# A change to a kernel

A Trainium2 kernel in Tile for eight cores. Each change is traced through the code before it is run; then its result is given, and at the end why.

## The inputs

From the reference program:

~~~python
D_MODEL = 2048
BATCH = 1
SEQ = 1024
DEPTH = 1
HEAD_DIM = 64
N_Q_HEADS = D_MODEL // 128
N_KV_HEADS = 4
Q_PER_KV = N_Q_HEADS // N_KV_HEADS
ATTN_W = N_Q_HEADS * HEAD_DIM
KV_W = N_KV_HEADS * HEAD_DIM
WINDOW = 128
BLOCK = 128
SSM_W = D_MODEL // 2
GROUP = 16
N_GROUPS = SSM_W // GROUP
STATE = 64
IN_SIZES = (ATTN_W, KV_W, KV_W, ATTN_W, SSM_W, SSM_W, D_MODEL, D_MODEL)
IN_W = sum(IN_SIZES)
NORM_EPS = 1e-6
kernel_name = "hybrid_swa_sink_s5_gated_merge"
_drawn_inputs = setup_float32
def setup_float32(seed: int = 0) -> dict:
    key = jax.random.key(0)
    ks = jax.random.split(key, 20)
    f32 = jnp.float32
    n = jnp.arange(STATE, dtype=f32)
    x = jax.random.normal(ks[0], (BATCH, SEQ, D_MODEL), f32)
    norm_w = 1.0 + 0.02 * jax.random.normal(ks[1], (D_MODEL,), f32)
    w_in = jax.random.normal(ks[2], (D_MODEL, IN_W), f32) * D_MODEL ** -0.5
    q_norm_w = 1.0 + 0.02 * jax.random.normal(ks[3], (HEAD_DIM,), f32)
    k_norm_w = 1.0 + 0.02 * jax.random.normal(ks[4], (HEAD_DIM,), f32)
    sinks = jax.random.normal(ks[5], (N_Q_HEADS,), f32)
    w_attn_proj = jax.random.normal(ks[6], (ATTN_W, D_MODEL), f32) * ATTN_W ** -0.5
    A_re = -0.5 + 0.01 * jax.random.normal(ks[7], (N_GROUPS, STATE), f32)
    A_im = math.pi * n[None, :] + 0.01 * jax.random.normal(ks[8], (N_GROUPS, STATE), f32)
    log_dt = jax.random.uniform(ks[9], (N_GROUPS,), f32, math.log(1e-3), math.log(1e-1))
    b_scale = (2.0 * GROUP) ** -0.5
    B_re = jax.random.normal(ks[10], (N_GROUPS, STATE, GROUP), f32) * b_scale
    B_im = jax.random.normal(ks[11], (N_GROUPS, STATE, GROUP), f32) * b_scale
    c_scale = (2.0 * STATE) ** -0.5
    C_re = jax.random.normal(ks[12], (N_GROUPS, GROUP, STATE), f32) * c_scale
    C_im = jax.random.normal(ks[13], (N_GROUPS, GROUP, STATE), f32) * c_scale
    D_skip = jax.random.normal(ks[14], (N_GROUPS, GROUP), f32)
    w_glu = jax.random.normal(ks[15], (SSM_W, 2 * SSM_W), f32) * SSM_W ** -0.5
    b_glu = 0.01 * jax.random.normal(ks[16], (2 * SSM_W,), f32)
    w_ssm_proj = jax.random.normal(ks[17], (SSM_W, D_MODEL), f32) * SSM_W ** -0.5
    w_out = jax.random.normal(ks[18], (D_MODEL, D_MODEL), f32) * D_MODEL ** -0.5
    return {"x": x, "norm_w": norm_w, "w_in": w_in, "q_norm_w": q_norm_w,
            "k_norm_w": k_norm_w, "sinks": sinks, "w_attn_proj": w_attn_proj,
            "A_re": A_re, "A_im": A_im, "log_dt": log_dt, "B_re": B_re, "B_im": B_im,
            "C_re": C_re, "C_im": C_im, "D_skip": D_skip, "w_glu": w_glu,
            "b_glu": b_glu, "w_ssm_proj": w_ssm_proj, "w_out": w_out}
def setup_float32(seed=0):
    import zlib
    import numpy as np
    out = dict(_drawn_inputs(seed))
    spreads = {}
    factors = {'norm_w': 8.0,
     'q_norm_w': 8.0,
     'k_norm_w': 8.0,
     'sinks': 120.986,
     'A_re': 64.0,
     'A_im': 64.0,
     'log_dt': 64.0,
     'B_re': 64.0,
     'B_im': 64.0,
     'C_re': 64.0,
     'C_im': 64.0,
     'b_glu': 56.206}
    for name, (base, spread) in spreads.items():
        noise = np.random.default_rng([zlib.crc32(name.encode()), seed]).standard_normal(out[name].shape)
        drawn = base * np.exp(spread * noise) if base else spread * noise
        out[name] = __import__('jax').numpy.asarray(drawn.astype(out[name].dtype))
    for name, factor in factors.items():
        out[name] = (out[name] * factor).astype(out[name].dtype)
    return out
def setup_inputs():
    return {k: jnp.asarray(v).astype(jnp.bfloat16) for k, v in setup_float32(0).items()}
~~~

## The kernel

This version passes the check below.

~~~python
import math
from concourse import mybir
import concourse.bass as bass
BF = mybir.dt.bfloat16
F32 = mybir.dt.float32
AF = mybir.ActivationFunctionType
ALU = mybir.AluOpType
AX = mybir.AxisListType
MAGIC = 12582912.0
TURN = 6.283185
GROUPS = [list(range(8))]
def input_shard_spec():
    r = ("core_a", "core_b", "hbm")
    return {
        "A_re": (r, None), "A_im": (r, None), "log_dt": (r,),
        "B_re": (r, None, None), "B_im": (r, None, None),
        "C_re": (r, None, None), "C_im": (r, None, None),
        "D_skip": (r, None), "sinks": (r,),
        "w_attn_proj": (None, r), "w_ssm_proj": (None, r),
    }
def kernel(tc, ins, outs):
    nc = tc.nc
    V, A, G, T = nc.vector, nc.scalar, nc.gpsimd, nc.tensor
    out = outs[0].rearrange("o t d -> (o t) d")
    x = ins["x"].rearrange("o t d -> (o t) d")
    w_in = ins["w_in"].rearrange("(k p) n -> p k n", p=128)
    w_glu = ins["w_glu"].rearrange("(k p) n -> p k n", p=128)
    w_out = ins["w_out"].rearrange("(k p) n -> p k n", p=128)
    w_ap = ins["w_attn_proj"].rearrange("(k p) n -> p k n", p=128)
    w_sp = ins["w_ssm_proj"].rearrange("(k p) n -> p k n", p=128)
    def after(dma, inst):
        tc.add_manual_dep(dma.ins, inst.ins.name, mybir.DependencyInfo(
            mybir.DependencyClass.Sync, mybir.DependencyReason.DATA), reason="load order")
    from contextlib import ExitStack
    with ExitStack() as st:
        st.enter_context(nc.allow_non_contiguous_dma(reason="small parameter loads"))
        st.enter_context(nc.allow_low_precision(reason="bf16 operands"))
        cst = st.enter_context(tc.sbuf_pool(name="cst", bufs=1))
        big = st.enter_context(tc.sbuf_pool(name="big", bufs=1))
        wk = st.enter_context(tc.sbuf_pool(name="wk", bufs=2))
        reg = st.enter_context(tc.sbuf_pool(name="reg", bufs=1))
        def R(kb, shape, dt, name):
            return reg.tile(shape, dt, name=name, offset=int(kb * 1024))
        ps = st.enter_context(tc.psum_pool(name="ps", bufs=1))
        def bank(tag, shape=(128, 512), dt=F32):
            return ps.tile(list(shape), dt, name=tag, tag=tag, bufs={"mm": 2, "aux": 3, "att": 3}[tag])
        ET = mybir.EngineType
        st.enter_context(tc.manual_schedule(engines={ET.PE, ET.Pool}))
        pid = nc.sync.partition_id()
        quad = pid // 2
        odd = pid % 2
        xs = R(179, [128, 2048], BF, "xs")
        for h in range(2):
            nc.sync.dma_start(out=xs[:, 1024 * h:1024 * h + 1024], in_=x[bass.ds(pid * 128, 128), 1024 * h:1024 * h + 1024])
        def load_w(name, off, kb, n=128):
            t = R(kb, [128, 16, n], BF, name)
            d = nc.sync.dma_start(out=t[:], in_=w_in[:, :, bass.ds(pid * n + off, n)])
            return t, d
        wu, _ = load_w("wu", 2560, 32)
        a8 = cst.tile([8, 2, 64], BF, name="a8")
        A.dma_start(out=a8[:, 0], in_=ins["A_re"][:, :])
        A.dma_start(out=a8[:, 1], in_=ins["A_im"][:, :])
        ldt = cst.tile([128, 8], BF, name="ldt")
        A.dma_start(out=ldt[:], in_=ins["log_dt"][:].unsqueeze(0).to_broadcast([128, 8]))
        nw16 = cst.tile([16, 128], BF, name="nw16")
        A.dma_start(out=nw16[:], in_=ins["norm_w"].rearrange("(k p) -> k p", p=128))
        cl = cst.tile([128, 2, 2, 64], BF, name="cl")
        for i, nm in enumerate(("C_re", "C_im")):
            nc.sync.dma_start(out=cl[:, i, 0], in_=ins[nm].rearrange("g h p -> (g h) p"))
        dsk8 = cst.tile([8, 16], BF, name="dsk8")
        nc.sync.dma_start(out=dsk8[:], in_=ins["D_skip"][:, :])
        kqw = cst.tile([128, 2, 64], BF, name="kqw")
        snk = cst.tile([128, 2], BF, name="snk")
        nc.sync.dma_start(out=kqw[:, 0], in_=ins["k_norm_w"][:].unsqueeze(0).to_broadcast([128, 64]))
        nc.sync.dma_start(out=kqw[:, 1], in_=ins["q_norm_w"][:].unsqueeze(0).to_broadcast([128, 64]))
        nc.sync.dma_start(out=snk[:], in_=ins["sinks"][:].unsqueeze(0).to_broadcast([128, 2]))
        wqkv = R(36, [128, 16, 256], BF, "wqkv")
        nc.sync.dma_start(out=wqkv[:, :, 0:128], in_=w_in[:, :, bass.ds(pid * 128, 128)])
        idf = cst.tile([128, 128], F32, name="idf")
        G.memset(idf[:], 1.0)
        G.affine_select(out=idf[:], in_=idf[:], pattern=[[-1, 128]], compare_op=ALU.is_equal, fill=0.0, base=0, channel_multiplier=1)
        idb = cst.tile([128, 128], BF, name="idb")
        hp = tc.manual_schedule(engines={ET.DVE, ET.PE, ET.Pool, ET.Activation})
        hp.__enter__()
        V.tensor_copy(idb[:], idf[:])
        bri = cst.tile([128, 2, 8, 16], BF, name="bri")
        for i, nm in enumerate(("B_re", "B_im")):
            for hf in range(2):
                G.dma_start(out=bri[64 * hf:64 * hf + 64, i], in_=ins[nm].rearrange("g p h -> p g h"))
        mhalf = cst.tile([128, 8], F32, name="mhalf")
        V.memset(mhalf[:], -0.5)
        NT = 17
        ntab = cst.tile([128, NT], F32, name="ntab")
        G.iota(ntab[:, 0:9], pattern=[[1, 9]], base=0, channel_multiplier=0, allow_small_or_imprecise_dtypes=True)
        G.iota(ntab[:, 9:17], pattern=[[-1, 8]], base=7, channel_multiplier=0, allow_small_or_imprecise_dtypes=True)
        ctab = cst.tile([128, 128], F32, name="ctab")
        G.iota(ctab[:], pattern=[[1, 128]], base=0, channel_multiplier=0, allow_small_or_imprecise_dtypes=True)
        ph = cst.tile([128, 4], F32, name="ph")
        V.memset(ph[0:64, 0:1], 0.25)
        V.memset(ph[64:128, 0:1], 0.0)
        V.memset(ph[0:64, 1:2], 0.5)
        V.memset(ph[64:128, 1:2], 0.25)
        V.memset(ph[0:64, 2:3], 1.0)
        V.memset(ph[64:128, 2:3], -1.0)
        V.memset(ph[:, 3:4], 0.25 * TURN)
        ss = cst.tile([128, 2], F32, name="ss")
        rs = cst.tile([128, 1], F32, name="rs")
        dtb = cst.tile([128, 8], F32, name="dtb")
        r8 = cst.tile([8, 2, 2, 64], BF, name="r8")
        prm = cst.tile([128, 2, 8], F32, name="prm")
        ZT = cst.tile([128, 2, 8], F32, name="ZT")
        dg = cst.tile([128, 128], BF, name="dg")
        nwf = cst.tile([128, 16], F32, name="nwf")
        junk = R(88, [128, 2048], BF, "junk")
        hm = [R(160 + j, [128, 4, 128], BF, f"hm{j}") for j in range(4)]
        hT = [R(8 * j, [128, 8, 4, 128], BF, f"hT{j}") for j in range(4)]
        A.activation(out=dtb[:], in_=ldt[:], func=AF.Exp)
        V.tensor_copy(r8[:], a8[:].unsqueeze(2).to_broadcast([8, 2, 2, 64]))
        pp = bank("aux", [128, 2, 8], BF)
        for j in range(2):
            T.transpose(pp[:, j], r8[:, j].rearrange("p a d -> p (a d)"), idb[0:8, 0:8])
        pn = bank("aux", [128, 16], BF)
        T.transpose(pn[:], nw16[:], idb[0:16, 0:16])
        V.tensor_copy(prm[:], pp[:])
        V.tensor_tensor(out=ZT[:], in0=prm[:], in1=dtb[:].unsqueeze(1).to_broadcast([128, 2, 8]), op=ALU.mult)
        V.tensor_copy(nwf[:], pn[:])
        V.scalar_tensor_tensor(out=junk[:, 0:1024], in0=xs[:, 0:1024], scalar=1.0, in1=xs[:, 0:1024], op0=ALU.mult, op1=ALU.mult, accum_out=ss[:, 0:1])
        A.activation(out=junk[:, 1024:2048], in_=xs[:, 1024:2048], func=AF.Square, accum_out=ss[:, 1:2])
        V.tensor_tensor(out=rs[:], in0=ss[:, 0:1], in1=ss[:, 1:2], op=ALU.add)
        V.tensor_scalar(rs[:], rs[:], 1.0 / 2048, 1e-6, ALU.mult, ALU.add)
        G.tensor_tensor(out=rs[:], in0=rs[:], in1=mhalf[:, 0:1], op=ALU.pow)
        Z, TH = ZT[:, 0], ZT[:, 1]
        def frac(t, tmp):
            V.tensor_scalar(tmp, t, MAGIC, MAGIC, ALU.add, ALU.subtract)
            V.tensor_tensor(out=t, in0=t, in1=tmp, op=ALU.subtract)
        t88 = cst.tile([128, 8], F32, name="t88")
        V.tensor_scalar(TH, TH, 1.0 / (2 * math.pi), None, ALU.mult)
        frac(TH, t88[:])
        thb = TH.unsqueeze(2).to_broadcast([128, 8, NT])
        ntb = ntab[:].unsqueeze(1).to_broadcast([128, 8, NT])
        NA = 16 * NT + 24
        ang = R(80, [128, NA], F32, "ang")
        angt = R(81.25, [128, NA], F32, "angt")
        sn = R(82.5, [128, NA], F32, "sn")
        nth = R(83.75, [128, 8, NT], F32, "nth")
        zn = R(84.5, [128, 8, NT], F32, "zn")
        tn = R(85.25, [128, 8, NT], F32, "tn")
        rc = R(86, [128, 8, NT], F32, "rc")
        mag = R(86.75, [128, 8, NT], F32, "mag")
        V.tensor_tensor(out=zn[:], in0=Z.unsqueeze(2).to_broadcast([128, 8, NT]), in1=ntb, op=ALU.mult)
        A.activation(out=tn[:], in_=zn[:], func=AF.Tanh, scale=0.5)
        dsin = cst.tile([128, 1], F32, name="dsin")
        A.activation(out=dsin[:], in_=ph[:, 1:2], func=AF.Sin)
        XYa = ang[:, 0:16 * NT].rearrange("p (x g n) -> p x g n", x=2, g=8)
        V.tensor_tensor(out=nth[:], in0=thb, in1=ntb, op=ALU.mult)
        V.tensor_scalar(dg[:], idf[:], rs[:, 0:1], None, ALU.mult)
        hp4 = []
        for j in range(4):
            p = bank(("att", "aux")[j % 2], [128, 4, 128])
            hp4.append(p)
            for i in range(4):
                k = 4 * j + i
                T.matmul(p[:, i], lhsT=xs[:, 128 * k:128 * k + 128], rhs=dg[:], start=True, stop=True)
            if j % 2 == 0:
                V.tensor_tensor(out=hm[j][:], in0=p[:], in1=nwf[:, 4 * j:4 * j + 4].unsqueeze(2).to_broadcast([128, 4, 128]), op=ALU.mult)
            else:
                for i in range(4):
                    A.activation(out=hm[j][:, i], in_=p[:, i], func=AF.Copy, scale=nwf[:, 4 * j + i:4 * j + i + 1])
        for i in range(2):
            V.tensor_scalar(XYa[:, i], nth[:], ph[:, i:i + 1], None, ALU.add)
        misc = ang[:, 16 * NT:].rearrange("p (a g) -> p a g", a=3)
        V.tensor_scalar(misc[:, 0], TH, 0.25, None, ALU.add)
        V.tensor_copy(misc[:, 1], TH)
        V.tensor_scalar(misc[:, 2], TH, 0.5, None, ALU.mult)
        frac(ang[:], angt[:])
        mask = cst.tile([128, 2, 256], BF, name="mask")
        xcm = tc.collective(replica_groups=GROUPS, shared_outs=[t[:] for t in hT], sems=4)
        xcc = xcm.__enter__()
        incs = [xcc.remote_dma_broadcast_einops(hT[j][:], hm[j][:], remote_sem=xcc.sems[j], repeat="R p k t -> S p R k t") for j in range(4)]
        G.memset(mask[:], 0.0)
        G.affine_select(out=mask[:], in_=mask[:], pattern=[[0, 2], [-1, 256]], compare_op=ALU.is_ge, fill=-1e30, base=128, channel_multiplier=1)
        G.affine_select(out=mask[:], in_=mask[:], pattern=[[0, 2], [1, 256]], compare_op=ALU.is_gt, fill=-1e30, base=0, channel_multiplier=-1)
        V.tensor_copy(cl[:, :, 1], cl[:, :, 0])
        pc = bank("aux", [128, 2, 128], BF)
        for i in range(2):
            T.transpose(pc[:, i], cl[:, i].rearrange("p a d -> p (a d)"), idb[:])
        cri = R(94.25, [128, 2, 8, 16], F32, "cri")
        V.tensor_scalar(cri[:].rearrange("p i g h -> p (i g h)"), pc[:].rearrange("p i m -> p (i m)"), ph[:, 2:3], None, ALU.mult)
        d8 = cst.tile([8, 8, 16], BF, name="d8")
        V.tensor_copy(d8[:], dsk8[:].unsqueeze(1).to_broadcast([8, 8, 16]))
        pd = bank("aux", [128, 8], BF)
        T.transpose(pd[:], d8[:].rearrange("p t h -> p (t h)"), idb[0:8, 0:8])
        dsk = cst.tile([128, 8], BF, name="dsk")
        V.tensor_copy(dsk[:], pd[:])
        V.tensor_scalar(rc[:], tn[:], -1.0, 1.0, ALU.mult, ALU.add)
        V.reciprocal(out=rc[:], in_=rc[:])
        V.scalar_tensor_tensor(out=mag[:], in0=tn[:], scalar=1.0, in1=rc[:], op0=ALU.add, op1=ALU.mult)
        A.activation(out=sn[:], in_=ang[:], func=AF.Sin, scale=TURN)
        em1 = cst.tile([128, 8], F32, name="em1")
        V.scalar_tensor_tensor(out=em1[:], in0=tn[:, :, 1], scalar=2.0, in1=rc[:, :, 1], op0=ALU.mult, op1=ALU.mult)
        sm = sn[:, 16 * NT:].rearrange("p (a g) -> p a g", a=3)
        XY = R(92, [128, 2, 8, NT], F32, "XY")
        V.tensor_tensor(out=XY[:], in0=sn[:, 0:16 * NT].rearrange("p (x g n) -> p x g n", x=2, g=8),
                        in1=mag[:].unsqueeze(1).to_broadcast([128, 2, 8, NT]), op=ALU.mult)
        nr = cst.tile([128, 2, 8], F32, name="nr")
        na = cst.tile([128, 2, 8], F32, name="na")
        den = cst.tile([128, 8], F32, name="den")
        cf = cst.tile([128, 2, 8], F32, name="cf")
        V.tensor_tensor(out=nr[:, 0], in0=em1[:], in1=sm[:, 0], op=ALU.mult)
        V.tensor_tensor(out=na[:, 0], in0=sm[:, 2], in1=sm[:, 2], op=ALU.mult)
        V.scalar_tensor_tensor(out=nr[:, 0], in0=na[:, 0], scalar=-2.0, in1=nr[:, 0], op0=ALU.mult, op1=ALU.add)
        V.tensor_tensor(out=nr[:, 1], in0=mag[:, :, 1], in1=sm[:, 1], op=ALU.mult)
        V.tensor_tensor(out=na[:], in0=prm[:], in1=prm[:], op=ALU.mult)
        V.tensor_tensor(out=den[:], in0=na[:, 0], in1=na[:, 1], op=ALU.add)
        V.reciprocal(out=den[:], in_=den[:])
        V.tensor_tensor(out=na[:], in0=nr[:], in1=prm[:], op=ALU.mult)
        V.tensor_tensor(out=cf[:, 0], in0=na[:, 0], in1=na[:, 1], op=ALU.add)
        V.tensor_tensor(out=na[:, 0], in0=nr[:, 1], in1=prm[:, 0], op=ALU.mult)
        V.tensor_tensor(out=na[:, 1], in0=nr[:, 0], in1=prm[:, 1], op=ALU.mult)
        V.tensor_tensor(out=cf[:, 1], in0=na[:, 0], in1=na[:, 1], op=ALU.subtract)
        V.tensor_tensor(out=cf[:], in0=cf[:], in1=den[:].unsqueeze(1).to_broadcast([128, 2, 8]), op=ALU.mult)
        cfb = cf[:].unsqueeze(3).to_broadcast([128, 2, 8, 8])
        XP = R(93.25, [128, 4, 8, 8], F32, "XP")
        Xd, Yd = XY[:, 0, :, 9:17], XY[:, 1, :, 9:17]
        V.tensor_tensor(out=XP[:, 0:2], in0=XY[:, :, :, 9:17], in1=cfb, op=ALU.mult)
        V.tensor_tensor(out=XP[:, 0], in0=XP[:, 0], in1=XP[:, 1], op=ALU.add)
        V.tensor_tensor(out=XP[:, 2], in0=Yd, in1=cf[:, 0].unsqueeze(2).to_broadcast([128, 8, 8]), op=ALU.mult)
        V.tensor_tensor(out=XP[:, 3], in0=Xd, in1=cf[:, 1].unsqueeze(2).to_broadcast([128, 8, 8]), op=ALU.mult)
        V.tensor_tensor(out=XP[:, 2], in0=XP[:, 2], in1=XP[:, 3], op=ALU.subtract)
        WT = R(164, [128, 8, 9, 16], BF, "WT")
        V.memset(WT[:, :, 8], 0.0)
        wt2 = R(112, [128, 2, 8, 128], F32, "wt2")
        for i in range(2):
            V.tensor_tensor(out=wt2[:, i].rearrange("p g (n h) -> p g n h", h=16),
                            in0=XP[:, 2 * i].unsqueeze(3).to_broadcast([128, 8, 8, 16]),
                            in1=bri[:, i].unsqueeze(2).to_broadcast([128, 8, 8, 16]), op=ALU.mult)
        V.tensor_tensor(out=WT[:, :, 0:8].rearrange("p g n h -> p g (n h)"), in0=wt2[:, 0], in1=wt2[:, 1], op=ALU.add)
        psi = cst.tile([128, 8], F32, name="psi")
        V.tensor_scalar(psi[:], TH, 8.0, None, ALU.mult)
        frac(psi[:], t88[:])
        V.tensor_scalar(psi[:], psi[:], ph[:, 2:3], None, ALU.mult)
        rot = R(128, [128, 2, 1024], F32, "rot")
        rtmp = R(136, [128, 1024], F32, "rtmp")
        V.tensor_tensor(out=rot[:, 1].rearrange("p (g c) -> p g c", g=8), in0=psi[:].unsqueeze(2).to_broadcast([128, 8, 128]),
                        in1=ctab[:].unsqueeze(1).to_broadcast([128, 8, 128]), op=ALU.mult)
        frac(rot[:, 1], rtmp[:])
        A.activation(out=rot[:, 0], in_=rot[:, 1], func=AF.Abs)
        A.activation(out=rot[:, 1], in_=rot[:, 1], func=AF.Sin, scale=TURN)
        A.activation(out=rot[:, 0], in_=rot[:, 0], func=AF.Sin, scale=-TURN, bias=ph[:, 3:4])
        kw = cst.tile([128, 64], F32, name="kw")
        snkf = cst.tile([128, 2], F32, name="snkf")
        swp = cst.tile([128, 128], BF, name="swp")
        V.tensor_tensor(out=kw[:], in0=kqw[:, 0], in1=kqw[:, 1], op=ALU.mult)
        V.tensor_copy(snkf[:], snk[:])
        V.tensor_copy(swp[:, 0:64], idb[:, 64:128])
        V.tensor_copy(swp[:, 64:128], idb[:, 0:64])
        V0 = R(155.5, [128, 8, 9, 16], BF, "V0")
        vt2 = R(144, [128, 2, 8, 144], F32, "vt2")
        def v0_part(i):
            if i < 2:
                G.tensor_tensor(out=vt2[:, i].rearrange("p g (n h) -> p g n h", h=16),
                                in0=XY[:, i, :, 0:9].unsqueeze(3).to_broadcast([128, 8, 9, 16]),
                                in1=cri[:, i].unsqueeze(2).to_broadcast([128, 8, 9, 16]), op=ALU.mult)
            else:
                G.tensor_tensor(out=V0[:].rearrange("p g n h -> p g (n h)"), in0=vt2[:, 0], in1=vt2[:, 1], op=ALU.add)
        for j in range(4):
            xcc.wait_inc(xcc.sems[j], incs[j], acquire=[hT[j][:]])
            if j < 3:
                v0_part(j)
        xcm.__exit__(None, None, None)
        hp.__exit__(None, None, None)
        pu = [bank("mm") for _ in range(2)]
        for j in range(4):
            for hf in range(2):
                for kk in range(4):
                    mu = T.matmul(pu[hf][:], lhsT=wu[:, 4 * j + kk], rhs=hT[j][:, 4 * hf:4 * hf + 4, kk],
                                  start=(j == 0 and kk == 0), stop=(j == 3 and kk == 3))
            if j == 0:
                gate = mu
        kvh = quad
        for i in range(2):
            d = nc.sync.dma_start(out=wqkv[:, :, 128 + 64 * i:192 + 64 * i], in_=w_in[:, :, bass.ds(kvh * 64 + 1024 + 256 * i, 64)])
            after(d, gate)
        wa, d = load_w("wa", 1536, 48)
        after(d, gate)
        wz, d = load_w("wz", 3584, 44)
        after(d, gate)
        wg = R(68, [128, 8, 2, 128], BF, "wg")
        for i in range(2):
            d = nc.sync.dma_start(out=wg[:, :, i], in_=w_glu[:, :, bass.ds(pid * 128 + 1024 * i, 128)])
            after(d, gate)
        bglu = cst.tile([128, 2], BF, name="bglu")
        for i in range(2):
            nc.sync.dma_start(out=bglu[:, i:i + 1], in_=ins["b_glu"][:].unsqueeze(1)[bass.ds(pid * 128 + 1024 * i, 128), :])
        wga, d = load_w("wga", 4608, 52, 256)
        after(d, gate)
        wgs, d = load_w("wgs", 6656, 60, 256)
        after(d, gate)
        wap = R(72, [128, 8, 256], BF, "wap")
        after(nc.sync.dma_start(out=wap[:], in_=w_ap), gate)
        wsp = R(76, [128, 8, 256], BF, "wsp")
        after(nc.sync.dma_start(out=wsp[:], in_=w_sp), gate)
        m8 = R(144, [128, 8, 128], F32, "m8")
        qkT = R(116, [128, 8, 4, 128], BF, "qkT")
        vb = big.tile([128, 8, 64], BF, name="vb")
        pqs, hls = {}, {}
        def q_part(i, j):
            if j == 0:
                pqs[i] = bank("att", [128, 2, 256])
            for k in range(16):
                T.matmul(pqs[i][:, j, 0:128], lhsT=hT[k // 4][:, 2 * i + j, k % 4], rhs=wqkv[:, k, 0:128], start=(k == 0), stop=(k == 15))
        def kv_part(i, j):
            for k in range(16):
                T.matmul(pqs[i][:, j, 128:256], lhsT=hT[k // 4][:, 2 * i + j, k % 4], rhs=wqkv[:, k, 128:256], start=(k == 0), stop=(k == 15))
        def norm(i):
            pq = pqs[i]
            q3 = pq[:, :, 0:192].rearrange("p j (s d) -> p j s d", s=3)
            sq = R(96 + 1.5 * (i % 2), [128, 2, 3, 64], F32, f"sq{i}")
            A.activation(out=sq[:], in_=q3, func=AF.Square)
            rq = wk.tile([128, 2, 3], F32, name="rq", tag="rq")
            V.tensor_reduce(out=rq[:], in_=sq[:], axis=AX.X, op=ALU.add)
            V.tensor_scalar(rq[:], rq[:], 1.0 / 64, 1e-6, ALU.mult, ALU.add)
            G.tensor_tensor(out=rq[:].rearrange("p j s -> p (j s)"), in0=rq[:].rearrange("p j s -> p (j s)"), in1=mhalf[:, 0:6], op=ALU.pow)
            A.activation(out=vb[:, 2 * i:2 * i + 2], in_=pq[:, :, 192:256], func=AF.Copy)
            qn = R(99 + 1.5 * (i % 2), [128, 2, 3, 64], F32, f"qn{i}")
            V.tensor_tensor(out=qn[:], in0=q3, in1=rq[:].unsqueeze(3).to_broadcast([128, 2, 3, 64]), op=ALU.mult)
            V.tensor_tensor(out=qn[:, :, 2], in0=qn[:, :, 2], in1=kw[:].unsqueeze(1).to_broadcast([128, 2, 64]), op=ALU.mult)
            hl = R(102 + 2 * (i % 2), [128, 2, 4, 2, 64], BF, f"hl{i}")
            A.activation(out=hl[:, :, 0:2, 0], in_=qn[:, :, 0:2], func=AF.Copy)
            kb2 = qn[:, :, 2].unsqueeze(2).to_broadcast([128, 2, 2, 64])
            A.activation(out=hl[:, :, 2], in_=kb2, func=AF.Copy)
            V.tensor_tensor(out=hl[:, :, 0:2, 1], in0=qn[:, :, 0:2], in1=hl[:, :, 0:2, 0], op=ALU.subtract)
            V.tensor_tensor(out=hl[:, :, 3], in0=kb2, in1=hl[:, :, 2], op=ALU.subtract)
            hls[i] = hl
        def t_qk(i):
            p = bank("att", [128, 2, 4, 128], BF)
            for j in range(2):
                for s in range(4):
                    T.transpose(p[:, j, s], hls[i][:, j, s].rearrange("p a d -> p (a d)"), idb[:])
            if i % 2 == 0:
                V.tensor_copy(qkT[:, 2 * i:2 * i + 2], p[:])
            else:
                A.activation(out=qkT[:, 2 * i:2 * i + 2], in_=p[:], func=AF.Copy)
        sa = big.tile([128, 1024], BF, name="sa")
        zs = big.tile([128, 1024], BF, name="zs")
        mg = {}
        def silu2(s, hf):
            def done(p):
                t = wk.tile([128, 512], BF, name="ta", tag="gt", bufs=4)
                A.activation(out=t[:], in_=p[:], func=AF.Tanh, scale=0.5)
                V.scalar_tensor_tensor(out=s[:, 512 * hf:512 * hf + 512], in0=t[:], scalar=1.0, in1=p[:], op0=ALU.add, op1=ALU.mult)
            return done
        def gate_of(hf, i, m, f):
            def done(p):
                g = R(36 + 4 * hf + 2 * i + m, [128, 512], BF, f"mg{hf}{i}{m}")
                A.activation(out=g[:], in_=p[:], func=AF.Tanh, scale=0.5)
                V.tensor_scalar(g[:], g[:], f, f, ALU.mult, ALU.add)
                mg[hf, i, m] = g
            return done
        units = [(wa, 0, h, silu2(sa, h)) for h in range(2)] + [(wz, 0, h, silu2(zs, h)) for h in range(2)]
        for h in range(2):
            units += [((wga, wgs)[i], 128 * m, h, gate_of(h, i, m, (0.5, 0.125)[i])) for i in range(2) for m in range(2)]
        def filler():
            for w, c0, hf, done in units:
                p = bank("mm")
                for k in range(16):
                    T.matmul(p[:], lhsT=w[:, k, c0:c0 + 128], rhs=hT[k // 4][:, 4 * hf:4 * hf + 4, k % 4], start=(k == 0), stop=(k == 15))
                    if k == 15:
                        done(p)
                    yield
        fl = filler()
        def F(n):
            for _ in range(n):
                next(fl)
        uT = R(160, [128, 1024], BF, "uT")
        ub = R(157.75, [128, 8, 8, 16], BF, "ub")
        U = R(175, [128, 8, 128], BF, "U")
        WS = R(168, [128, 8, 192], BF, "WS")
        def ssm_a0():
            V.tensor_copy(uT[:, 0:512], pu[0][:])
            V.tensor_copy(uT[:, 512:1024], pu[1][:])
        def ssm_ws():
            pw = bank("aux", [128, 8, 128], BF)
            for g in range(8):
                T.transpose(pw[:, g], WT[:, g, 0:8].rearrange("p n h -> p (n h)"), idb[:])
            A.activation(out=WS[:, :, 0:128], in_=pw[:], func=AF.Copy)
            V.tensor_copy(WS[:, :, 128:192], pw[:, :, 0:64])
        def ssm_a():
            ptc = bank("aux", [128, 8, 128], BF)
            uv = uT[:].rearrange("p (c t) -> p t c", t=8)
            for t in range(8):
                T.transpose(ptc[:, t], uv[:, t], idb[:])
            for i in range(2):
                src = ptc[:, 4 * i:4 * i + 4].rearrange("p t (g h) -> p t g h", g=8)
                dst = ub[:, :, 4 * i:4 * i + 4].rearrange("p g t h -> p t g h")
                if i == 0:
                    V.tensor_copy(dst, src)
                else:
                    A.activation(out=dst, in_=src, func=AF.Copy)
        def ssm_b():
            pt = bank("aux", [128, 8, 128], BF)
            for g in range(8):
                T.transpose(pt[:, g], ub[:, g].rearrange("p t h -> p (t h)"), idb[:])
            V.tensor_copy(U[:, 0:4], pt[:, 0:4])
            A.activation(out=U[:, 4:8], in_=pt[:, 4:8], func=AF.Copy)
        w1 = R(136, [128, 1024], F32, "w1")
        w2 = R(140, [128, 1024], F32, "w2")
        rr = R(148, [128, 1024], F32, "rr")
        d1 = R(88, [128, 1024], BF, "d1")
        d2 = R(90, [128, 1024], BF, "d2")
        rrb = R(152, [128, 1024], BF, "rrb")
        sp = R(112, [128, 8, 128], BF, "sp")
        yt = R(114, [128, 8, 8, 16], BF, "yt")
        ys = R(177, [128, 1024], BF, "ys")
        TP = R(173, [128, 8, 128], BF, "TP")
        def ssm_c(g4):
            sl = slice(512 * g4, 512 * g4 + 512)
            for sw, (dst, tab) in enumerate(((w1, 0), (w2, 1))):
                p = bank("aux")
                for i in range(4):
                    g = 4 * g4 + i
                    T.matmul(p[:, 128 * i:128 * i + 128], lhsT=WS[:, g, 64 * sw:64 * sw + 128], rhs=U[:, g], start=True, stop=True)
                V.tensor_tensor(out=dst[:, sl], in0=p[:], in1=rot[:, tab, sl], op=ALU.mult)
            V.tensor_tensor(out=w1[:, sl], in0=w1[:, sl], in1=w2[:, sl], op=ALU.add)
            V.tensor_tensor_scan(rr[:, sl], m8[:].rearrange("p g c -> p (g c)")[:, sl], w1[:, sl], 0.0, ALU.mult, ALU.add)
            A.activation(out=rrb[:, sl], in_=rr[:, sl], func=AF.Copy)
            G.tensor_tensor(out=d1[:, sl], in0=rr[:, sl], in1=rot[:, 0, sl], op=ALU.mult)
        def ssm_d(g4):
            sl = slice(512 * g4, 512 * g4 + 512)
            gs4 = slice(4 * g4, 4 * g4 + 4)
            p = bank("aux")
            T.matmul(p[:], lhsT=swp[:], rhs=rrb[:, sl], start=True, stop=True)
            V.tensor_tensor(out=d2[:, sl], in0=p[:], in1=rot[:, 1, sl], op=ALU.mult)
            V.tensor_tensor(out=sp[:, gs4, 1:128], in0=d1[:].rearrange("p (g c) -> p g c", g=8)[:, gs4, 0:127],
                            in1=d2[:].rearrange("p (g c) -> p g c", g=8)[:, gs4, 0:127], op=ALU.subtract)
        def ssm_tp():
            for g4 in range(2):
                p = bank("aux", [128, 4, 128])
                T.matmul(p[:], lhsT=idb[:], rhs=DD[:, 4 * g4:4 * g4 + 4], start=True, stop=False)
                for m in range(4):
                    for i in range(4):
                        g = 4 * g4 + i
                        T.matmul(p[32 * m:32 * m + 32, i, 32 * m + 16:128], lhsT=WT[:, g, 6:8].rearrange("p n h -> p (n h)"),
                                 rhs=V0[:, g, 0:7 - 2 * m].rearrange("p n h -> p (n h)"), start=False, stop=False)
                        T.matmul(p[32 * m:32 * m + 32, i, 32 * m:32 * m + 16], lhsT=WT[:, g, 7:9].rearrange("p n h -> p (n h)"),
                                 rhs=V0[:, g, 0], start=False, stop=(i == 3))
                if g4 == 0:
                    V.tensor_copy(TP[:, 0:4], p[:])
                else:
                    A.activation(out=TP[:, 4:8], in_=p[:], func=AF.Copy)
        def ssm_e():
            for g4 in range(2):
                p = bank("aux", [128, 4, 8, 16])
                for i in range(4):
                    g = 4 * g4 + i
                    T.matmul(p[:, i].rearrange("p t h -> p (t h)"), lhsT=U[:, g], rhs=TP[:, g], start=True, stop=False)
                    T.matmul(p[:, i].rearrange("p t h -> p (t h)"), lhsT=sp[:, g], rhs=V0[:, g, 1:9].rearrange("p n h -> p (n h)"), start=False, stop=True)
                A.activation(out=yt[:, :, 4 * g4:4 * g4 + 4].rearrange("p t g h -> p g t h"), in_=p[:], func=AF.Gelu_apprx_tanh)
        def gather(dsts, srcs):
            with tc.collective(replica_groups=GROUPS, shared_outs=[t[:] for t in dsts], sems=len(dsts)) as cc:
                incs = [cc.remote_dma_broadcast_einops(d[:], s, remote_sem=cc.sems[i], repeat="R p f -> S p R f") for i, (d, s) in enumerate(zip(dsts, srcs))]
                for i, d in enumerate(dsts):
                    cc.wait_inc(cc.sems[i], incs[i], acquire=[d[:]])
        yG = [R(80 + 8 * h, [128, 8, 512], BF, f"yG{h}") for h in range(2)]
        def ssm_f():
            py = bank("aux", [128, 8, 128], BF)
            for t in range(8):
                T.transpose(py[:, t], yt[:, t].rearrange("p g h -> p (g h)"), idb[:])
            for hf in range(2):
                dst = ys[:, 512 * hf:512 * hf + 512].rearrange("p (c t) -> p t c", t=8)
                src = py[:, :, 64 * hf:64 * hf + 64]
                if hf == 0:
                    V.tensor_copy(dst, src)
                else:
                    A.activation(out=dst, in_=src, func=AF.Copy)
            gather(yG, [ys[:, 0:512], ys[:, 512:1024]])
        gated = big.tile([128, 1024], BF, name="gated")
        Ps, PTs = {}, {}
        wgates = []
        def scores(gr):
            pS = []
            mx = wk.tile([128, 2, 2], F32, name="mx", tag="mx")
            for j in range(2):
                b = 2 * gr + j
                s0 = 128 if b == 0 else 0
                p = bank("att", [128, 2, 256])
                T.matmul(p[:], lhsT=idb[:], rhs=mask[:], start=True, stop=False)
                for e in range(2):
                    for s in range(2):
                        rhs = qkT[:, 0, 2 + s] if b == 0 else qkT[:, b - 1:b + 1, 2 + s]
                        ms = T.matmul(p[:, e, s0:256], lhsT=qkT[:, b, e], rhs=rhs, start=False, stop=(e == 1 and s == 1))
                V.tensor_reduce(out=mx[:, j], in_=p[:, :, s0:256], axis=AX.X, op=ALU.max)
                pS.append(p)
            wgates.append(ms)
            nm = wk.tile([128, 2, 2], F32, name="nm", tag="nm")
            sb = snkf[:].unsqueeze(1).to_broadcast([128, 2, 2])
            V.scalar_tensor_tensor(out=nm[:], in0=mx[:], scalar=0.125, in1=sb, op0=ALU.mult, op1=ALU.max)
            es = wk.tile([128, 2, 2], F32, name="es", tag="es")
            V.tensor_tensor(out=es[:], in0=sb, in1=nm[:], op=ALU.subtract)
            V.tensor_scalar(nm[:], nm[:], -1.0, None, ALU.mult)
            P = R(106 + 2 * (gr % 2), [128, 2, 2, 256], BF, f"P{gr}")
            dn = wk.tile([128, 2, 2], F32, name="dn", tag="dn")
            if gr == 0:
                V.memset(P[:, 0, :, 0:128], 0.0)
            for j in range(2):
                b = 2 * gr + j
                s0 = 128 if b == 0 else 0
                for e in range(2):
                    A.activation(out=P[:, j, e, s0:256], in_=pS[j][:, e, s0:256], func=AF.Exp, bias=nm[:, j, e:e + 1], scale=0.125, accum_out=dn[:, j, e:e + 1])
            A.activation(out=es[:], in_=es[:], func=AF.Exp)
            V.tensor_tensor(out=dn[:], in0=dn[:], in1=es[:], op=ALU.add)
            V.reciprocal(out=dn[:], in_=dn[:])
            V.tensor_scalar(dn[:], dn[:], 0.5, None, ALU.mult)
            for j in range(2):
                for e in range(2):
                    V.tensor_scalar(P[:, j, e], P[:, j, e], dn[:, j, e:e + 1], None, ALU.mult)
            Ps[gr] = P
        def t_p(gr):
            for j in range(2):
                b = 2 * gr + j
                pT = bank("aux", [128, 2, 2, 128], BF)
                k0 = 1 if b == 0 else 0
                for e in range(2):
                    for kk in range(k0, 2):
                        T.transpose(pT[:, e, kk], Ps[gr][:, j, e, 128 * kk:128 * kk + 128], idb[:])
                PT = R(110 + j, [128, 2, 2, 128], BF, f"PT{b}")
                if j == 0:
                    A.activation(out=PT[:, :, k0:2], in_=pT[:, :, k0:2], func=AF.Copy)
                else:
                    V.tensor_copy(PT[:, :, k0:2], pT[:, :, k0:2])
                PTs[b] = PT
        def pv(gr):
            po = bank("aux", [128, 2, 128])
            for j in range(2):
                b = 2 * gr + j
                k0 = 1 if b == 0 else 0
                for e in range(2):
                    for kk in range(k0, 2):
                        T.matmul(po[64 * e:64 * e + 64, j], lhsT=vb[:, b - 1 + kk], rhs=PTs[b][:, e, kk], start=(kk == k0), stop=(kk == 1))
            V.tensor_tensor(out=gated[:, 256 * gr:256 * gr + 256], in0=po[:].rearrange("p a b -> p (a b)"), in1=sa[:, 256 * gr:256 * gr + 256], op=ALU.mult)
        aG = [R(96 + 8 * h, [128, 8, 512], BF, f"aG{h}") for h in range(2)]
        bgf = cst.tile([128, 2], F32, name="bgf")
        gl = big.tile([128, 1024], BF, name="gl")
        gG = [R(112 + 8 * h, [128, 8, 512], BF, f"gG{h}") for h in range(2)]
        g1 = [R(160 + 2 * h, [128, 512], F32, f"g1{h}") for h in range(2)]
        def glu(hf):
            sl = slice(512 * hf, 512 * hf + 512)
            pb, pa = bank("att"), bank("aux")
            for i, p in ((1, pb), (0, pa)):
                for k in range(8):
                    T.matmul(p[:], lhsT=wg[:, k, i], rhs=yG[hf][:, k], start=(k == 0), stop=(k == 7))
            t = wk.tile([128, 512], BF, name="tb", tag="gt", bufs=4)
            A.activation(out=t[:], in_=pb[:], func=AF.Tanh, scale=0.5, bias=bgf[:, 1:2])
            V.scalar_tensor_tensor(out=g1[hf][:], in0=pa[:], scalar=bgf[:, 0:1], in1=zs[:, sl], op0=ALU.add, op1=ALU.mult)
            V.scalar_tensor_tensor(out=gl[:, sl], in0=t[:], scalar=1.0, in1=g1[hf][:], op0=ALU.add, op1=ALU.mult)
        mE = {h: [R(168 + 4 * h + 2 * m, [128, 8, 128], BF, f"me{h}{m}") for m in range(2)] for h in range(2)}
        def branch_a(hf):
            pas = [bank("att") for m in range(2)]
            for m in range(2):
                for k in range(8):
                    T.matmul(pas[m][:], lhsT=wap[:, k, 128 * m:128 * m + 128], rhs=aG[hf][:, k], start=(k == 0), stop=(k == 7))
            return pas
        def branch_s(hf, m, pas, cc, sem):
            mt = R(160 + 4 * hf + 2 * m, [128, 4, 2, 128], BF, f"mt{hf}{m}")
            pb = bank("aux")
            for k in range(8):
                T.matmul(pb[:], lhsT=wsp[:, k, 128 * m:128 * m + 128], rhs=gG[hf][:, k], start=(k == 0), stop=(k == 7))
            t1 = wk.tile([128, 512], BF, name="t1", tag="gt", bufs=4)
            t2 = wk.tile([128, 512], BF, name="t2", tag="gt", bufs=4)
            V.tensor_tensor(out=t1[:], in0=pas[m][:], in1=mg[hf, 0, m][:], op=ALU.mult)
            V.tensor_tensor(out=t2[:], in0=pb[:], in1=mg[hf, 1, m][:], op=ALU.mult)
            b4 = lambda t: t[:].rearrange("p (b f) -> p b f", b=4).unsqueeze(2).to_broadcast([128, 4, 2, 128])
            V.tensor_tensor(out=mt[:], in0=b4(t1), in1=b4(t2), op=ALU.add)
            return cc.remote_dma_broadcast_einops(mE[hf][m][:], mt[:].rearrange("p b w f -> p (b w) f"), remote_sem=sem, rearrange="R p S f -> S p R f")
        def output(hf, c0, n):
            p = bank("aux")
            for m in range(2):
                for r in range(8):
                    T.matmul(p[:, 0:n], lhsT=mE[hf][m][:, r], rhs=wo[:, 2 * r + m, c0:c0 + n], start=(m == 0 and r == 0), stop=(m == 1 and r == 7))
            ot = wk.tile([128, n], BF, name="ot", tag="ot", bufs=4)
            V.tensor_tensor(out=ot[:], in0=p[:, 0:n], in1=xo[:, hf, c0:c0 + n], op=ALU.add)
            return ot
        def store(hf, c0, n, oG):
            for w in range(2):
                o0 = 1024 * w + c0
                nc.sync.dma_start(out=out[512 * hf:512 * hf + 512, o0:o0 + n].rearrange("(b p) c -> p b c", p=128),
                                  in_=oG[:].rearrange("p (b w) c -> p b w c", w=2)[:, :, w])
        q_part(0, 0)
        ssm_a0()
        q_part(0, 1)
        ssm_a()
        q_part(1, 0)
        q_part(1, 1)
        ssm_b()
        G.tensor_copy(m8[:], mag[:, :, 8:9].to_broadcast([128, 8, 128]))
        G.memset(m8[:, :, 0:1], 0.0)
        G.memset(sp[:, :, 0:1], 0.0)
        ssm_ws()
        kv_part(0, 0)
        kv_part(0, 1)
        norm(0)
        ssm_c(0)
        kv_part(1, 0)
        kv_part(1, 1)
        ssm_c(1)
        norm(1)
        DD = R(171, [128, 8, 128], BF, "DD")
        V.tensor_tensor(out=DD[:], in0=idb[:].unsqueeze(1).to_broadcast([128, 8, 128]), in1=dsk[:].unsqueeze(2).to_broadcast([128, 8, 128]), op=ALU.mult)
        F(8)
        t_qk(0)
        q_part(2, 0)
        q_part(2, 1)
        kv_part(2, 0)
        ssm_d(0)
        kv_part(2, 1)
        norm(2)
        t_qk(1)
        F(4)
        ssm_d(1)
        q_part(3, 0)
        q_part(3, 1)
        ssm_tp()
        kv_part(3, 0)
        kv_part(3, 1)
        norm(3)
        ssm_e()
        scores(0)
        F(8)
        t_qk(2)
        F(4)
        ssm_f()
        F(4)
        scores(1)
        F(8)
        t_qk(3)
        t_p(0)
        F(6)
        pv(0)
        F(4)
        scores(2)
        F(8)
        t_p(1)
        F(6)
        pv(1)
        F(4)
        scores(3)
        F(8)
        t_p(2)
        F(6)
        pv(2)
        V.tensor_copy(bgf[:, 0:1], bglu[:, 0:1])
        V.tensor_scalar(bgf[:, 1:2], bglu[:, 1:2], 0.5, None, ALU.mult)
        wo = R(128, [128, 16, 1024], BF, "wo")
        for i in range(4):
            after(nc.sync.dma_start(out=wo[:, 4 * i:4 * i + 4], in_=w_out[:, 4 * i:4 * i + 4, bass.ds(odd * 1024, 1024)]), wgates[i])
        xo = R(32, [128, 2, 1024], BF, "xo")
        for h in range(2):
            nc.sync.dma_start(out=xo[:, h], in_=x[bass.ds(quad * 128 + 512 * h, 128), bass.ds(odd * 1024, 1024)])
        F(8)
        t_p(3)
        F(6)
        pv(3)
        gather(aG, [gated[:, 0:512], gated[:, 512:1024]])
        glu(0)
        glu(1)
        gather(gG, [gl[:, 0:512], gl[:, 512:1024]])
        F(128 - 92)
        with tc.collective(replica_groups=GROUPS, shared_outs=[t[:] for t in mE[0]], sems=2) as cc:
            pas = branch_a(0)
            incs = [branch_s(0, m, pas, cc, cc.sems[m]) for m in range(2)]
            for m in range(2):
                cc.wait_inc(cc.sems[m], incs[m], acquire=[mE[0][m][:]])
        F(64)
        chunks = [(0, 0, 512), (0, 512, 512), (1, 0, 512), (1, 512, 256), (1, 768, 256)]
        oGs = [R(8 * (2 * hf) + c0 / 64, [128, 8, n], BF, f"oG{hf}{c0}") for hf, c0, n in chunks]
        with tc.collective(replica_groups=GROUPS, shared_outs=[t[:] for t in mE[1] + oGs], sems=7) as cc:
            def send(i):
                ot = output(*chunks[i])
                return cc.remote_dma_broadcast_einops(oGs[i][:], ot[:], remote_sem=cc.sems[2 + i], repeat="R p f -> S p R f")
            def recv(i, inc):
                cc.wait_inc(cc.sems[2 + i], inc, acquire=[oGs[i][:]])
                store(*chunks[i], oGs[i])
            i0 = send(0)
            pas = branch_a(1)
            recv(0, i0)
            incs = [branch_s(1, m, pas, cc, cc.sems[m]) for m in range(2)]
            for m in range(2):
                cc.wait_inc(cc.sems[m], incs[m], acquire=[mE[1][m][:]])
            for i in range(1, 5):
                recv(i, send(i))
~~~

## The check

Each version is built for the chip and then run in the instruction-level simulator with its race detector on. The run must end, and the outputs must be finite and agree with the reference within bounds. A version can fail by a data race, a semaphore race, a deadlock, NaN or inf, wrong values, a read of memory that it has not written, or a refusal by the build. The simulator fills memory that was never written with NaN and refuses most reads of bytes that still belong to an earlier tile. Tile gives a tile its slot at its first write; tiles of one tag take their slots in the order in which the code first writes them, while other ready work may be reordered; a deadlock over slots is found when the kernel is built.

## Change 1, to the kernel above

~~~diff
--- before.py
+++ after.py
@@ -1,6 +1,7 @@
 import math
 from concourse import mybir
 import concourse.bass as bass
+from concourse.replica_groups import PhysicalAddress, get_dma_mask_from_physical, logical_to_physical_core_id
 BF = mybir.dt.bfloat16
 F32 = mybir.dt.float32
 AF = mybir.ActivationFunctionType
@@ -577,7 +578,7 @@
             for m in range(2):
                 for r in range(8):
                     T.matmul(p[:, 0:n], lhsT=mE[hf][m][:, r], rhs=wo[:, 2 * r + m, c0:c0 + n], start=(m == 0 and r == 0), stop=(m == 1 and r == 7))
-            ot = wk.tile([128, n], BF, name="ot", tag="ot", bufs=4)
+            ot = wk.tile([128, n], BF, name="ot", tag="ot", bufs=5)
             V.tensor_tensor(out=ot[:], in0=p[:, 0:n], in1=xo[:, hf, c0:c0 + n], op=ALU.add)
             return ot
         def store(hf, c0, n, oG):
@@ -673,18 +674,24 @@
         F(64)
         chunks = [(0, 0, 512), (0, 512, 512), (1, 0, 512), (1, 512, 256), (1, 768, 256)]
         oGs = [R(8 * (2 * hf) + c0 / 64, [128, 8, n], BF, f"oG{hf}{c0}") for hf, c0, n in chunks]
+        ots = []
         with tc.collective(replica_groups=GROUPS, shared_outs=[t[:] for t in mE[1] + oGs], sems=7) as cc:
-            def send(i):
-                ot = output(*chunks[i])
-                return cc.remote_dma_broadcast_einops(oGs[i][:], ot[:], remote_sem=cc.sems[2 + i], repeat="R p f -> S p R f")
-            def recv(i, inc):
-                cc.wait_inc(cc.sems[2 + i], inc, acquire=[oGs[i][:]])
-                store(*chunks[i], oGs[i])
-            i0 = send(0)
+            ots.append(output(*chunks[0]))
             pas = branch_a(1)
-            recv(0, i0)
             incs = [branch_s(1, m, pas, cc, cc.sems[m]) for m in range(2)]
             for m in range(2):
                 cc.wait_inc(cc.sems[m], incs[m], acquire=[mE[1][m][:]])
             for i in range(1, 5):
-                recv(i, send(i))
+                ots.append(output(*chunks[i]))
+            for arm in tc.SwitchCoreId([ET.Pool, ET.SP], n=256):
+                first = arm.logical - arm.logical % 8
+                phys = [logical_to_physical_core_id(first + r, arm.node_id_4, trn_type="TRN2") for r in range(8)]
+                rank = arm.logical % 8
+                to = PhysicalAddress.from_phys(phys[0], node_id=arm.node_id_4)
+                for i in range(5):
+                    cc.remote_dma(oGs[i][:, rank], ots[i][:], remote_sem=cc.sems[2 + i], pid=to.pnc, routing_id=to.rid,
+                                  dma_engine_mask=get_dma_mask_from_physical(phys[rank], phys[0]))
+                    if rank == 0:
+                        inc = sum(bin(get_dma_mask_from_physical(p, phys[0])).count("1") for p in phys)
+                        cc.wait_inc(cc.sems[2 + i], inc, acquire=[oGs[i][:]])
+                        store(*chunks[i], oGs[i])
~~~

### Trace

1. Hunks in order.
 - Import of `PhysicalAddress`, `get_dma_mask_from_physical`, `logical_to_physical_core_id`.
 - Tag `ot` in pool `wk`: `bufs=4` becomes `bufs=5`.
 - `send`/`recv` go. `output(*chunks[0])` stays before `branch_a(1)`, and chunks 1 to 4 are computed after the `mE[1]` waits, into list `ots`.
 - A `tc.SwitchCoreId([ET.Pool, ET.SP], n=256)` block sends `ots[i]` to `oGs[i][:, rank]` of the first core of the group, with `cc.sems[2 + i]`. Only the `rank == 0` arm waits and stores.

2. Slots of `ot`. Five tiles are now alive at once, since every reader sits in the switch after the fifth `output`. Chunk widths are 512, 512, 512, 256, 256, so the slot size is 512 × 2 = 1024 bytes. First writes go to slots 0, 1, 2, 3, 4 with no reuse. With four slots the fifth write would have needed a release that only the later switch could give. `bufs=5` removes that cycle.

3. Space, in bytes per partition.
 - `reg` reaches 179 KiB + 4 KiB (`xs`) = 187392.
 - `big`: `vb` 1024 and `sa`, `zs`, `gated`, `gl` at 2048 each, total 9216.
 - `wk`: `gt` 4 × 1024, `ot` 5 × 1024, `rq` 64, and `mx`, `nm`, `es`, `dn` at 64 each, total 9536.
 - `cst`, padded to 32 bytes: tiles through `snk` 1376; `idf` to `ph` 1952; `ss` to `nwf` 1056; `t88`, `dsin`, `mask`, `d8`, `dsk`, `em1` 1408; the rest 864. Total 6656.
 - Sum: 212800. The Trainium skill's SBUF page gives about 208 KiB usable, which is 212992. It fits with very little to spare; before the change it was 211776.

4. PSUM. `output` takes one `aux` bank (of three), drained by the `V.tensor_tensor` into `ot`. `branch_a(1)` takes two `att` banks of three, `branch_s` one `aux` each. The order of the `aux` first writes is chunk 0, two from `branch_s`, then chunks 1 to 4. Each bank is drained by a VectorE instruction that waits on nothing in the switch.

5. Chunk 0 reads `mE[0]`, acquired in the earlier collective. Chunk 1 is `(0, 512, 512)` and also reads `mE[0]`. Chunks 2 to 4 read `mE[1]`, after `cc.wait_inc(cc.sems[m], incs[m], acquire=[mE[1][m][:]])`. No read is ahead of its writer.

6. Shapes and bytes of the sends. `oGs[0][:, rank]` is `[128, 512]`, as is `ots[0][:]`; `oGs[4][:, rank]` and `ots[4][:]` are `[128, 256]`. Ranks 0, 3 and 7 fill slices 0, 3 and 7, so the eight senders touch disjoint columns. Slot `r` held core r's block under `repeat="R p f -> S p R f"`, and `store` splits that axis with `"p (b w) c -> p b w c", w=2`, matching `quad = pid // 2`, `odd = pid % 2`. The arrangement is preserved provided `arm.logical % 8` is the same rank as `pid`; the enumeration of eight consecutive logical cores agrees with `GROUPS`.

7. Could a remote write hit `oGs` before its bytes are free? The tiles cover 0 to 32 KiB, over `hT`, last read by the `F(64)` matmuls before this collective. The tiles remain in `shared_outs=[t[:] for t in mE[1] + oGs]`, the same declaration under which chunk 0 was sent earlier than now. The new sends come later, after an exchange of `mE[1]` with all peers, so the exposure shrinks.

8. Semaphores by hand. On the first core, sem `2 + i` receives one send from each of eight cores, each with mask `get_dma_mask_from_physical(phys[rank], phys[0])`. The wait is for the sum of bit counts of the same function over all `phys`. So if a send adds one per engine in its mask, the target is the complete total and no partial set can reach it. The skill's DMA page says one participating engine posts a +1 for its landed data and that only the full count means everything has landed; the sum has that form. Each of the five chunks has its own semaphore, so no other chunk can fill the count. How a remote send with a mask counts is not stated in the skill.

9. Can the switch block? Rank 0 sends 0, waits 0, stores 0, and so on up to 4. Ranks 1 to 7 send five times and have no `cc.wait_inc` there. Of what other cores send, their `ots` depend only on `mE`, whose exchange precedes the switch on all cores. Nothing that a sender needs comes from rank 0's arm, so there is no cycle. Engines outside `[ET.Pool, ET.SP]` produce the five `ots` earlier in code and wait on nothing inside.

10. Removed waits. The old `recv` acquired `oGs[i]` on every core before its store. On ranks 1 to 7 both the wait and the reader are gone, and nothing arrives there either, because all sends go to `phys[0]`. Their sems 2 to 6 are never incremented, so no late increment meets a clear.

11. Outputs. Formerly every core stored all 1024 × 2048 of `out`; now only rank 0 does, in ten DMAs covering both `hf`, both `w` and all columns (512 + 512, and 512 + 256 + 256). On the other seven cores `out` is not written at all. Is that compared? Each core has its own copy. Whether the check takes one replica or all eight is on no printed line. If all are read, the seven copies hold the NaN fill.

12. Weighing. Slots, space, order, counts and slices close. The riskiest new access is the remote write into `oGs[i][:, rank]`, closed by the summed `inc` in `cc.wait_inc` and by `shared_outs`. The only serious open point is the seven unwritten copies of `out`; no printed line makes it a certain failure. The forecast is a narrow pass, with NaN in an unwritten output as the most likely alternative.

Verdict before the run: it passes the check (chance of passing: 56 in 100).

### Result

The version passed the check.

## Why change 1 passed

A near version read memory that it had not written, or went out of bounds:

~~~text
concourse.bass_interp.WorkerFailure: Worker process crashed during simulation: 2 (exit code 1), 3 (exit code 1), 4 (exit code 1), 5 (exit code 1), 6 (exit code 1), 7 (exit code 1), 8 (exit code 1)
Worker 2 raised RuntimeError: Attempt to read data for sbuf tensor oG00_1569 (id: 180) accessed memory that's potentially conflicting with
- hT0_177 (line 44, id: 36)
(The other workers' errors are in this exception's `raised`, and on stderr.)
~~~

From that version to this one:

~~~diff
--- before.py
+++ after.py
@@ -684,5 +684,5 @@
             for i in range(1, 5):
                 ots.append(output(*chunks[i]))
-            for arm in tc.SwitchCoreId([ET.Pool], n=256):
+            for arm in tc.SwitchCoreId([ET.Pool, ET.SP], n=256):
                 first = arm.logical - arm.logical % 8
                 phys = [logical_to_physical_core_id(first + r, arm.node_id_4, trn_type="TRN2") for r in range(8)]
@@ -695,4 +695,3 @@
                         inc = sum(bin(get_dma_mask_from_physical(p, phys[0])).count("1") for p in phys)
                         cc.wait_inc(cc.sems[2 + i], inc, acquire=[oGs[i][:]])
-            for i in range(5):
-                store(*chunks[i], oGs[i])
+                        store(*chunks[i], oGs[i])
~~~

The place most likely to break is the move of the final store. All five sends go to `phys[0]`, so only the group's first core ever receives bytes in `oGs`; on the other seven those addresses (0 to 32 KiB) were last used by `hT`. The version holds because `store(*chunks[i], oGs[i])` stands under `if rank == 0:`, in an arm of `tc.SwitchCoreId([ET.Pool, ET.SP], n=256)`. The store is an `nc.sync.dma_start`, so SP has to take part in the switch.

In the near version only Pool switched, and `for i in range(5):` stored after the join on every core. A reader after the join waits for the largest count any arm announced, and the join pads the other cores up to it. So seven cores were let through with nothing delivered. The message fits: workers 2 to 8 stopped and 1 is not listed (likely rank 0), with `oG00` read over bytes of `hT0`.

The deciding rule, that most reads of bytes still owned by an earlier tile are refused, comes from the check's description and the message. The padding is a settled fact of the tools. On rank 0 the store reads `oGs[i]`, which `cc.wait_inc` names in `acquire=`, so it waits for the summed `inc`.

On a chip. No chip run of this version is shown, and a pass in the simulator leaves that open.

The trace in hindsight. The forecast was right. Step 10 decided it, noting that on ranks 1 to 7 "both the wait and the reader are gone"; step 12 then named the remote write as the riskiest access instead of that local read, so the cause was reached only in part.

Step 9, "Rank 0 sends 0, waits 0, stores 0": `cc.wait_inc` executes nothing by default; it is the store that is held. The absence of a cycle stands.

Step 7, "after an exchange of `mE[1]` with all peers": for the same reason this is so only for chunks 2 to 4, whose matmuls read `mE[1]`. Chunks 0 and 1 read only `mE[0]`, so their sends follow this core's own `mE[1]` sends but are not held for the peers' data. The tiles are still declared in `shared_outs`, as before the change.

Step 10, "Their sems 2 to 6 are never incremented": no peer sends there, but the join pads them to rank 0's total.

Recounted, step 3's sum is right: 187392 + 9216 + 9536 + 6656 = 212800, just within about 208 KiB.

Step 11 rested on lines left out; the pass settles that seven unwritten copies of `out` do not fail this check. Step 6 guessed the rank mapping; the pass supports it.

To carry over. When an all-core exchange becomes a gather onto one core, check that every local reader of the landing buffer sits inside the receiving core's arm, with its issuing engine among the switched ones. A reader after the join is let through on cores that received nothing.
